# Two-layer trunk with attention, RWKV time mixing and gated feed-forward blocks

A Trainium2 kernel in Tile, and a series of changes to it. Each change is traced through the code, then its result is given.

The kernel keeps the activations `h` in SBUF and runs attention, a gated feed-forward block, an RWKV time-mixing layer and a second feed-forward block over them. Most weights arrive by DMA in `raw` tiles and are split into a high and a low F32R part, and `mm3` forms most products from three TensorE matmuls. Large working tiles share the tag `b` of one pool, for which `NB = 17` stands at the top, and weight pieces take tiles either from there or from `wp`. While the first feed-forward block runs, `keys_ahead` already loads the key weights and the first value weights. Inside `rwkv`, `order()` is traced under `tc.manual_schedule` for PE, DVE and Activation, which keeps the written order on these engines.

## The inputs

The reference program's inputs, by name, type and shape:

~~~text
x: float32 [1, 256, 1024]
norm_mix: float32 [2, 1024]
norm_ffn: float32 [2, 1024]
norm_final: float32 [1024]
attn_w_qkv: float32 [1, 1024, 3072]
attn_w_o: float32 [1, 1024, 1024]
rwkv_mu: float32 [1, 6, 1024]
rwkv_w_rkv: float32 [1, 3, 1024, 1024]
rwkv_w0: float32 [1, 1024]
rwkv_w1: float32 [1, 1024, 64]
rwkv_w2: float32 [1, 64, 1024]
rwkv_a0: float32 [1, 1024]
rwkv_a1: float32 [1, 1024, 64]
rwkv_a2: float32 [1, 64, 1024]
rwkv_g1: float32 [1, 1024, 128]
rwkv_g2: float32 [1, 128, 1024]
rwkv_k_k: float32 [1, 1024]
rwkv_k_a: float32 [1, 1024]
rwkv_r_k: float32 [1, 16, 64]
rwkv_lnx_w: float32 [1, 1024]
rwkv_lnx_b: float32 [1, 1024]
rwkv_w_o: float32 [1, 1024, 1024]
ffn_w_gate: float32 [2, 1024, 2816]
ffn_w_up: float32 [2, 1024, 2816]
ffn_conv_w: float32 [2, 3, 2816]
ffn_conv_b: float32 [2, 2816]
ffn_w_down: float32 [2, 2816, 1024]
~~~

## The kernel

This version passes the check below. Parts that the changes do not touch are left out, as marked.

~~~python
import math
from contextlib import ExitStack, nullcontext
from itertools import chain
import concourse.bass as bass
import concourse.tile as tile
from concourse import mybir
F32 = mybir.dt.float32
F32R = mybir.dt.float32r
I32 = mybir.dt.int32
AF = mybir.ActivationFunctionType
OP = mybir.AluOpType
AX = mybir.AxisListType.X
S, D, H, N, FF = 256, 1024, 16, 64, 2816
KT, FT, C = D // 128, FF // 128, 128
NB = 17
RMS_EPS, LNX_EPS = 1e-6, 64e-5
DEC = math.exp(-0.5)
NEG = -1e30
VEC = {}
_o = 0
for _n, _w in (("mix0", 8), ("mix1", 8), ("ffn0", 8), ("ffn1", 8), ("final", 8), ("mu", 48), ("w0", 8), ("a0", 8),
               ("k_k", 8), ("k_a", 8), ("r_k", 8), ("lnx_w", 8), ("lnx_b", 8), ("cw0", 66), ("cw1", 66),
# ... lines 23 to 25 left out
NVEC = _o
CON = {}
# ... lines 28 to 32 left out
NCON = _o
class Ring:
    def __init__(self, tl, n, width):
        self.tl, self.n, self.w, self.i = tl, n, width, 0
    def next(self):
        i = self.i % self.n
        self.i += 1
        return self.tl[:, i * self.w:(i + 1) * self.w]
def weave(gens, *others):
    gens, others, live = list(gens), list(others), []
    while gens or live or others:
        if gens:
            live.append(gens.pop(0))
        for group in (live, others):
            for g in list(group):
                try:
                    next(g)
                except StopIteration:
                    group.remove(g)
class Trunk:
    def __init__(self, ctx, tc, a):
        self.tc, self.nc, self.a = tc, tc.nc, a
        nc = self.nc
        pool = lambda n, b, **k: ctx.enter_context(tc.tile_pool(name=n, bufs=b, **k))
# ... lines 57 to 62 left out
        self.h = self.cst.tile([128, KT, S], F32, name="h")
        self.con = self.cst.tile([128, NCON], F32, name="con")
        self.vec = self.cst.tile([128, NVEC], F32, name="vec")
        self.eps = self.cst.tile([128, 3], F32, name="eps")
        nc.vector.memset(self.eps[:, 0:1], RMS_EPS)
        nc.vector.memset(self.eps[:, 1:2], LNX_EPS)
    def table(self, func, after):
        self.nc.scalar.activation(self.eps[:, 2:3], after[:, 0:1], func, scale=0.0)
    def b(self, shape, dt=F32, name="b"):
        return self.bp.tile(shape, dt, name=name, tag="b")
    def acc(self, shape):
        return self.psum.tile(shape, F32, name="acc", tag="acc")
    def pt(self, shape):
        return self.psum.tile(shape, F32, name="pt", tag="pt", bufs=2)
    def pu(self, shape):
        return self.psum.tile(shape, F32, name="pu", tag="pu", bufs=2)
    def t1(self, name="t1"):
        return self.wk.tile([128, S], F32, name=name, tag="t1", bufs=6)
    def t2(self, name="t2"):
        return self.wk.tile([128, 2, S], F32, name=name, tag="t2", bufs=3)
    def v(self, name, i):
        o = VEC[name] + i
        return self.vec[:, o:o + 1]
    def c(self, name, lo=0, n=128):
        o = CON[name] + lo
        return self.con[:, o:o + n]
    def raw(self):
        return self.rawp.tile([128, 1024], F32, name="raw")
    def pieces(self, dram, n, own=0, lead=0, after=False, fine=0):
        for i in range(n):
            raw = self.raw()
            t = (self.b if i >= n - own or i < lead else self.wp.tile)([128, 2, 1024], F32R, name="whl")
            w = 512 if i < fine else 1024
            for o in range(0, 1024, w):
                r = raw[:, o:o + w]
                with self.tc.issue_after(self.dma.ins) if after else nullcontext():
                    self.dma = self.nc.sync.dma_start(r, dram[i // 2][:, i % 2 * 1024 + o:i % 2 * 1024 + o + w])
                self.split_act(t[:, 0, o:o + w], t[:, 1, o:o + w], r)
            yield t[:, 0], t[:, 1]
    def split_act(self, hi, lo, src):
        return self.nc.scalar.copy(hi, src), self.nc.vector.tensor_sub(lo, src, hi.bitcast(F32))
    def mm3(self, out, lh, ll, rh, rl, start, stop):
        mm = self.nc.tensor.matmul
        mm(out, lhsT=lh, rhs=rh, start=start, stop=False, skip_group_check=True)
        mm(out, lhsT=lh, rhs=rl, start=False, stop=False, skip_group_check=True)
        mm(out, lhsT=ll, rhs=rh, start=False, stop=stop, skip_group_check=True)
    def begin(self, gname, split=True, tok=False):
        self.g, self.tok = gname, tok
        self.ss = self.wk.tile([128, S], F32, name="ss")
        self.xhi = self.xlo = None
        if split:
            self.xhi = self.b([128, KT, S], F32R, "xhi")
            self.xlo = self.b([128, KT, S], F32R, "xlo")
        self.hg = self.b([128, KT, S], name="hg") if gname == "final" else None
    def finish(self, kt):
        nc, h = self.nc, self.h[:, kt]
        if self.xhi is not None:
            g = self.v(self.g, kt)
            nc.scalar.activation(self.xhi[:, kt], h, AF.Identity, scale=g)
            nc.vector.scalar_tensor_tensor(self.xlo[:, kt], h, g, self.xhi[:, kt].bitcast(F32),
                                           op0=OP.mult, op1=OP.subtract)
        if kt == 0:
            nc.scalar.activation(self.ss, h, AF.Square)
        elif kt < 7 or self.tok:
            sq = self.t1("sq")
            nc.scalar.activation(sq, h, AF.Square)
            nc.vector.tensor_add(self.ss, self.ss, sq)
        else:
            self.s7 = self.wk.tile([128, S], F32, name="s7", bufs=1)
            nc.scalar.activation(self.s7, h, AF.Square)
        if self.hg is not None:
            nc.scalar.activation(self.hg[:, kt], h, AF.Copy, scale=self.v(self.g, kt))
    def rstd_tok(self):
        nc = self.nc
        ps = self.pt([128, 2])
        part = [self.ss] if self.tok else [self.ss, self.s7]
        for t in range(2):
            for i, z in enumerate(part):
                nc.tensor.matmul(ps[:, t:t + 1], lhsT=z[:, t * 128:t * 128 + 128], rhs=self.c("mean", 0, 1),
                                 start=t == i == 0, stop=i == len(part) - 1, skip_group_check=True)
        r = self.wk.tile([128, 2], F32, name="rtok")
        nc.scalar.activation(r, ps, AF.Sqrt, bias=self.eps[:, 0:1])
        nc.vector.reciprocal(r, r)
        return r
    def rstd(self):
        r = self.rstd_tok()
        ps = self.pt([128, S])
        for t in range(2):
            self.nc.tensor.transpose(ps[:, t * 128:t * 128 + 128], r[:, t:t + 1].to_broadcast([128, 128]),
                                     self.c("ident"))
        return ps
# ... lines 154 to 193 left out
    def attention(self, nxt="ffn0"):
        nc = self.nc
        xhi, xlo = self.xhi, self.xlo
        V = self.b([128, 2, D], name="V")
# ... lines 198 to 204 left out
        def unit(g, t):
# ... lines 206 to 217 left out
            if rt is None:
                rt = self.rstd_tok()
                self.table(AF.Exp, rt)
                cs = self.wk.tile([128, 2, 2, 64], F32, name="cs", bufs=1)
# ... lines 222 to 247 left out
        def soft(j):
# ... lines 249 to 253 left out
            for e, o in enumerate(half):
                nc.tensor.matmul(sc[e][:, 1:], lhsT=q[o, 128:], rhs=k[o], start=True, stop=True)
            sm, p = (z.next().rearrange("p (e t) -> p e t", e=2) for z in (smr, pr))
            for e in range(2):
                nc.vector.tensor_add(sm[:, e], sc[e].rearrange("p a b -> p (a b)"), self.c("amask", 0, 384))
            st = self.wk.tile([128, 4, 2, 2], F32, name="st", bufs=4)
# ... lines 260 to 263 left out
            for e in range(2):
                for i, w in enumerate(part):
                    nc.scalar.activation(p[:, e, w], sm[:, e, w], AF.Exp, scale=0.125, bias=st[:, 1, e, i:i + 1],
                                         accum_out=st[:, 2, e, i:i + 1])
            yield
            yield
            nc.vector.reciprocal(st[:, 3], st[:, 2])
            for e in range(2):
# ... lines 272 to 276 left out
                hd = 2 * j + e
                nc.scalar.copy(ptb[hd // 5][:, hd % 5], tp.rearrange("p a b -> p (a b)"))
            if j == H // 2 - 1:
                self.table(AF.Sqrt, p[:, 1])
        def mix(kt):
            po = self.pu([128, S])
            for e in range(2):
                hd, o = 2 * kt + e, slice(64 * e, 64 * e + 64)
                vv = slice(hd * 64, hd * 64 + 64)
                p = ptb[hd // 5][:, hd % 5]
                nc.tensor.matmul(po[o], lhsT=V[:, 0, vv], rhs=p[:, :256], start=True, stop=False,
                                 skip_group_check=True)
                nc.tensor.matmul(po[o, 128:], lhsT=V[:, 1, vv], rhs=p[:, 256:], start=False, stop=True,
                                 skip_group_check=True)
            self.split_act(oh[:, kt], ol[:, kt], po)
            return oh[:, kt], ol[:, kt]
# ... lines 293 to 296 left out
        def early():
            for _ in range(13):
                yield
            for kt in range(4):
                z.append(mix(kt))
                yield
        oh = self.b([128, KT, S], F32R, "oh")
        ol = self.b([128, KT, S], F32R, "ol")
        weave(chain.from_iterable((soft(j), iter(())) for j in range(H // 2)), units, early())
        wo = self.out_proj(self.pieces(self.a["wo0"], KT, own=4), nxt)
        next(wo)
        for kt in range(KT):
            if kt >= 4:
                z.append(mix(kt))
            wo.send(z[kt])
    def ffn(self, l, nxt, split=True, ahead=iter(())):
        nc = self.nc
        xhi, xlo = self.xhi, self.xlo
        rs = self.wk.tile([128, S], F32, name="rs", bufs=1)
        nc.scalar.copy(rs, self.rstd())
        gb = self.b([128, 3, 2, S + 2], name="gb")
        nc.gpsimd.memset(gb[:, :, :, 0:2], 0.0)
        tmp = Ring(self.b([128, 2048], name="ftmp"), 8, 256)
        hh = [(self.b([128, 8, S], F32R, "hh"), self.b([128, 8, S], F32R, "hl")) for _ in range(3)]
        w = self.pieces(self.a[f"wgu{l}"], 2 * FT)
        for f in range(FT):
            ps = self.acc([128, 2, S])
            for u in range(2):
                hi, lo = next(w)
                for kt in range(KT):
                    k = slice(kt * 128, kt * 128 + 128)
# ... lines 328 to 330 left out
            cw = lambda i: self.v(f"cw{l}", f * 3 + i)
            t = tmp.next()
            nc.scalar.activation(t, g[:, 0, 2:], AF.Identity, scale=cw(2), bias=self.v(f"cb{l}", f))
            nc.vector.scalar_tensor_tensor(t, g[:, 0, 1:S + 1], cw(1), t, op0=OP.mult, op1=OP.add)
            nc.vector.scalar_tensor_tensor(t, g[:, 0, 0:S], cw(0), t, op0=OP.mult, op1=OP.add)
            nc.scalar.activation(t, t, AF.Silu)
            nc.vector.tensor_mul(t, t, g[:, 1, 2:])
            self.split_act(hh[f // 8][0][:, f % 8], hh[f // 8][1][:, f % 8], t)
        self.table(AF.Sqrt, t)
        self.begin(nxt, split)
        w = self.pieces(self.a[f"wd{l}"], FT)
        blk = 0
        for fo in range(KT):
            ps = self.acc([128, S])
            for f in range(FT):
                if blk % 8 == 0:
                    hi, lo = next(w)
                    if blk % 16 == 8 and blk >= 16:
                        next(ahead, None)
                k = slice(blk % 8 * 128, blk % 8 * 128 + 128)
                blk += 1
                self.mm3(ps, hi[:, k], lo[:, k], hh[f // 8][0][:, f % 8], hh[f // 8][1][:, f % 8],
                         f == 0, f == FT - 1)
            nc.vector.tensor_add(self.h[:, fo], self.h[:, fo], ps)
            self.finish(fo)
    def keys_ahead(self):
        self.wvs, self.wv = [], self.pieces(self.a["wv"], KT, lead=1, after=True)
        for w in self.pieces(self.a["wk"], KT, own=KT, after=True):
            self.ahead.append(w)
            yield
        self.wvs.append(next(self.wv))
        yield
    def rwkv(self, nxt="ffn1"):
        nc, a, tc = self.nc, self.a, self.tc
        mm = nc.tensor.matmul
        ident, sel = self.c("ident"), self.c("sel", 0, 2)
        headr = self.wk.tile([128, 128], F32R, name="headr", bufs=1)
        nc.gpsimd.tensor_copy(headr, self.c("head"))
        wk = self.ahead
        l1 = self.b([128, 2, KT, 128], name="l1")
        nc.sync.dma_start(l1[:, 0], a["w1a1"])
        nc.sync.dma_start(l1[:, 1], a["g1"])
        l1m = self.b([128, KT, 128], name="l1m")
        for o, n in ((0, 1), (64, 4)):
            m = self.vec[:, VEC["mu"] + n * 8:VEC["mu"] + n * 8 + 8, None]
            nc.vector.tensor_mul(l1m[:, :, o:o + 64], l1[:, 0, :, o:o + 64], m.to_broadcast([128, KT, 64]))
        omk = self.wk.tile([128, KT], F32, name="omk", bufs=1)
        nc.vector.tensor_scalar(omk, self.vec[:, VEC["k_a"]:VEC["k_a"] + KT], -1.0, 1.0, op0=OP.mult, op1=OP.add)
        rs = self.rstd()
        self.table(AF.Sigmoid, rs)
        xn = self.b([128, KT, S + 1], name="xn")
        nc.gpsimd.memset(xn[:, :, 0:1], 0.0)
        xx = self.b([128, KT, S], name="xx")
        def mix(dst, n, kt):
            return nc.vector.scalar_tensor_tensor(dst, xx[:, kt], self.v("mu", n * 8 + kt), xn[:, kt, 1:],
                                                  op0=OP.mult, op1=OP.add)
        def hilo():
            return self.b([128, KT, S], F32R, "mhi"), self.b([128, KT, S], F32R, "mlo")
        def mix2(x, n, kt):
            t = self.t1("mx")
            return mix(t, n, kt), *self.split_act(x[0][:, kt], x[1][:, kt], t)
        pwa, pg = self.pt([128, S]), self.pu([128, S])
        def lora(kt):
            nc.vector.scalar_tensor_tensor(xn[:, kt, 1:], self.h[:, kt], self.v("mix1", kt), rs,
                                           op0=OP.mult, op1=OP.mult)
            nc.vector.tensor_sub(xx[:, kt], xn[:, kt, :S], xn[:, kt, 1:])
            mm(pwa, lhsT=l1[:, 0, kt], rhs=xn[:, kt, 1:], start=kt == 0, stop=False)
            t = self.t1("mx")
            mix(t, 5, kt)
            mm(pwa, lhsT=l1m[:, kt], rhs=xx[:, kt], start=False, stop=kt == 7)
            mm(pg, lhsT=l1[:, 1, kt], rhs=t, start=kt == 0, stop=kt == 7)
        xk = hilo()
        pk = []
        def key(fo, kts):
            f = slice(fo * 128, fo * 128 + 128)
            for kt in kts:
                self.mm3(pk[fo // 2][:, fo % 2], wk[kt][0][:, f], wk[kt][1][:, f], xk[0][:, kt], xk[1][:, kt],
                         kt == 0 and fo % 2 == 0, kt == 7)
        KK = self.b([128, KT, S], name="KK")
        A = self.b([128, KT, S], name="A")
        cm = self.b([128, KT, 2, C + 1], name="cm")
        KE = self.b([128, KT, S], name="KE")
        E2 = self.b([128, KT, 2, C], name="E2")
        E1, E2f = cm, E2.rearrange("p k c t -> p k (c t)")
        Bh, Kt, Kh = A, KK, KE
        xv = hilo()
        l2 = self.b([128, 2, D], name="l2")
        nc.sync.dma_start(l2[:, 0], a["w2a2"])
        nc.sync.dma_start(l2[:, 1], a["g2"])
        lt = self.wk.tile([128, S], F32, name="lt", bufs=1)
        gt = self.wk.tile([128, S], F32, name="gt", bufs=1)
        mid = self.wk.tile([128, KT, 2], F32, name="mid", bufs=1)
        fac = self.wk.tile([128, KT], F32, name="fac", bufs=1)
        two = [slice(2 * p, 2 * p + 2) for p in range(4)]
        def rates(p):
            pw, pa = self.pt([128, 2, S]), self.pu([128, 2, S])
            for e in range(2):
                f = slice((2 * p + e) * 128, (2 * p + e) * 128 + 128)
                mm(pw[:, e], lhsT=l2[:64, 0, f], rhs=lt[:64], start=True, stop=True)
                mm(pa[:, e], lhsT=l2[64:, 0, f], rhs=lt[64:], start=True, stop=True)
            sg = [self.t1("sg") for _ in range(2)]
            for e in range(2):
                fo = 2 * p + e
                nc.scalar.activation(sg[e], pw[:, e], AF.Sigmoid, bias=self.v("w0", fo))
                nc.scalar.activation(A[:, fo], pa[:, e], AF.Sigmoid, bias=self.v("a0", fo))
            return sg
        def decays(p, sg):
            j = two[p]
            for e in range(2):
                fo = 2 * p + e
                for c in range(2):
                    nc.vector.tensor_tensor_scan(cm[:, fo, c, 1:], self.c("ones"), sg[e][:, c * C:c * C + C], 0.0,
                                                 op0=OP.mult, op1=OP.add)
                nc.scalar.activation(KE[:, fo], A[:, fo], AF.Identity, scale=self.v("k_a", fo),
                                     bias=omk[:, fo:fo + 1])
            nc.vector.tensor_copy(mid[:, j], cm[:, j, :, C // 2])
            nc.vector.tensor_sub(cm[:, j], cm[:, j], mid[:, j, :, None].to_broadcast([128, 2, 2, C + 1]))
            nc.vector.tensor_add(fac[:, j], cm[:, j, 0, C], mid[:, j, 1])
        def powers(p):
            j = two[p]
            nc.scalar.activation(E2[:, j], cm[:, j, :, 1:], AF.Exp, scale=DEC)
            nc.scalar.activation(cm[:, j], cm[:, j], AF.Exp, scale=-DEC)
        def rated(p):
            nc.vector.tensor_mul(A[:, two[p]], A[:, two[p]], E2f[:, two[p]])
        def sums(dst, x):
            for e in range(2):
                for tt in range(2):
                    mm(dst[:, tt, 2 * e:2 * e + 2], lhsT=x[:, e, tt * 128:tt * 128 + 128], rhs=sel,
                       start=True, stop=True, skip_group_check=True)
        def spread(ps, r):
            for e in range(4):
                for tt in range(2):
                    mm(ps[e % 2 * 64:e % 2 * 64 + 64, e // 2, tt * 128:tt * 128 + 128],
                       lhsT=r[:, tt, e:e + 1].to_broadcast([128, 64]), rhs=ident, start=True, stop=True,
                       skip_group_check=True)
        sqs, rns = {}, {}
        def square_keys(p):
            nc.scalar.copy(KK[:, two[p]], pk[p])
            sqs[p] = self.t2("sq")
            for e in range(2):
                fo = 2 * p + e
                nc.scalar.activation(sqs[p][:, e], KK[:, fo], AF.Square, scale=self.v("k_k", fo))
        def key_norms(p):
            pn = self.pt([128, 2, 4])
            sums(pn, sqs[p])
            rns[p] = self.wk.tile([128, 2, 4], F32, name="rn")
            nc.scalar.activation(rns[p], pn, AF.Sqrt)
        def rates_of_keys(p):
            nc.vector.tensor_mul(KE[:, two[p]], KE[:, two[p]], KK[:, two[p]])
        def inverse_norms(p):
            nc.vector.tensor_scalar(rns[p], rns[p], 1e-12, None, op0=OP.max)
            nc.vector.reciprocal(rns[p], rns[p])
        def directions(p):
            j = two[p]
            ps = self.pu([128, 2, S])
            spread(ps, rns[p])
            for e in range(2):
                fo = 2 * p + e
                nc.vector.scalar_tensor_tensor(KK[:, fo], KK[:, fo], self.v("k_k", fo), ps[:, e],
                                               op0=OP.mult, op1=OP.mult)
            nc.vector.tensor_mul(A[:, j], A[:, j], KK[:, j])
            kk = KK[:, j].rearrange("p k (c t) -> p k c t", c=2)
            nc.vector.tensor_mul(kk, kk, E1[:, j, :, :C])
        def prod(dst, mask, x, y, q, new):
            ps = [n([128, 4, 128]) for n in new]
            for i in range(4):
                j, t = 2 * q + i // 2, slice(i % 2 * C, i % 2 * C + C)
                for e in range(2):
                    o = slice(64 * e, 64 * e + 64)
                    mm(ps[e][:, i], lhsT=x[o, j, t], rhs=y[o, j, t], start=True, stop=True)
            for e in range(2):
                if mask is None:
                    nc.scalar.copy(dst[e], ps[e])
                else:
                    m = self.c(mask).bitcast(I32)[:, None, :].to_broadcast([128, 4, 128])
                    nc.vector.copy_predicated(dst[e], m, ps[e])
        def at(k, c):
            return k // 4 * 8 + k % 2 * 4 + k // 2 % 2 * 2 + c
        def four(x, q):
            return [x[q // 2][:, i:i + 4] for i in (q % 2 * 8, q % 2 * 8 + 4)]
        def square(zero=True):
            t = [self.b([128, 16, 128], name="sqr") for _ in range(2)]
            if zero:
                for z in t:
                    nc.gpsimd.memset(z, 0.0)
            return t
        TT = square(False)
        VB = self.b([128, 2, D], name="VB")
        vps = {}
        def values(i, h):
            w, kp = i // 4, i % 4
            if kp == 0 and h == 0:
                vps[w] = [self.acc([128, 512]) for _ in range(2)]
            while len(wvs) <= i:
                wvs.append(next(wv))
            hi, lo = wvs[i]
            kt = 2 * kp + h
            f = slice(h * 512, h * 512 + 512)
            for tt in range(2):
                x = slice(tt * 128, tt * 128 + 128)
                self.mm3(vps[w][tt], xv[0][:, kt, x], xv[1][:, kt, x], hi[:, f], lo[:, f], kt == 0, kt == 7)
            if kt == 7:
                for tt in range(2):
                    nc.scalar.copy(VB[:, tt, w * 512:w * 512 + 512], vps[w][tt])
        def half(kt):
            if kt == 0:
                pk.extend(self.acc([128, 2, S]) for _ in range(4))
            for fo in range(KT):
                key(fo, (kt,))
        pend = []
        def mix_a(x, n, kt):
            t = self.t1("mx")
            mix(t, n, kt)
            nc.scalar.copy(x[0][:, kt], t)
            pend.append((x, kt, t))
        def mix_b():
            x, kt, t = pend.pop(0)
            nc.vector.tensor_sub(x[1][:, kt], t, x[0][:, kt].bitcast(F32))
        def mixes(x, n, kts):
            for kt in kts:
                mix_a(x, n, kt)
                while len(pend) > 1:
                    mix_b()
        wv, wvs = self.wv, self.wvs
        rest = range(4, KT)
        def order():
            for kt in range(7):
                lora(kt)
                if kt == 5:
                    mix_a(xk, 2, 0)
            mix_b()
            lora(7)
            nc.scalar.activation(lt[:64], pwa[:64], AF.Tanh)
            nc.scalar.copy(lt[64:], pwa[64:])
            nc.scalar.activation(gt, pg, AF.Sigmoid)
            half(0)
            mixes(xk, 2, (1, 2, 3, 4))
            nc.vector.memset(cm[:, :, :, 0:1], 0.0)
            s0 = rates(0)
            s1 = rates(1)
            half(1)
            mixes(xk, 2, (5,))
            decays(0, s0)
            mixes(xk, 2, (6,))
            decays(1, s1)
            mixes(xk, 2, (7,))
            mix_b()
            s2 = rates(2)
            s3 = rates(3)
            half(2)
            half(3)
            decays(2, s2)
            decays(3, s3)
            self.table(AF.Exp, A[:, 7])
            for p in range(4):
                powers(p)
            nc.scalar.activation(fac, fac, AF.Exp, scale=-DEC)
            self.table(AF.Sqrt, fac)
            key(0, rest)
            key(1, rest)
            square_keys(0)
            rated(0)
            mixes(xv, 3, (0, 1))
            rates_of_keys(0)
            key(2, rest)
            key(3, rest)
            square_keys(1)
            key_norms(0)
            rated(1)
            inverse_norms(0)
            key(4, rest)
            directions(0)
            key(5, rest)
            square_keys(2)
            rates_of_keys(1)
            key_norms(1)
            inverse_norms(1)
            key(6, rest)
            mixes(xv, 3, (2,))
            directions(1)
            key(7, rest)
            square_keys(3)
            rates_of_keys(2)
            rated(2)
            key_norms(2)
            inverse_norms(2)
            mixes(xv, 3, (3,))
            mix_b()
            prod(four(TT, 0), None, Bh, Kt, 0, (self.pt, self.pu))
            values(0, 0)
            directions(2)
            rates_of_keys(3)
            rated(3)
            key_norms(3)
            inverse_norms(3)
            mixes(xv, 3, (4,))
            prod(four(TT, 1), None, Bh, Kt, 1, (self.pt, self.pu))
            values(0, 1)
            directions(3)
            mixes(xv, 3, (5,))
            prod(four(TT, 2), None, Bh, Kt, 2, (self.pt, self.pu))
            values(1, 0)
            mixes(xv, 3, (6, 7))
            mix_b()
            prod(four(TT, 3), None, Bh, Kt, 3, (self.pt, self.pu))
        with tc.manual_schedule(engines={mybir.EngineType.PE, mybir.EngineType.DVE, mybir.EngineType.Activation}):
            order()
        gate = self.wk.tile([128, 3], F32, name="gate", bufs=1)
        ends = (nc.gpsimd.tensor_copy(gate[:, 0:1], KK[:, 6, 0:1]), nc.scalar.copy(gate[:, 1:2], TT[1][:, 0, 0:1]),
                nc.vector.tensor_copy(gate[:, 2:3], rns[3][:, 0, 0:1]))
        late = ExitStack()
        for x in ends:
            late.enter_context(tc.issue_after(x.ins))
        G = self.b([128, KT, S], name="G")
        for p in range(4):
            ps = self.pu([128, 2, S])
            for e in range(2):
                fo = 2 * p + e
                mm(ps[:, e], lhsT=l2[:, 1, fo * 128:fo * 128 + 128], rhs=gt, start=True, stop=True)
            nc.scalar.copy(G[:, 2 * p:2 * p + 2], ps)
        for i in range(3, 2 * KT):
            values(i // 2, i % 2)
        xr = self.b([128, KT, S], name="xr")
        for kt in range(KT):
            mix(xr[:, kt], 0, kt)
        GX = self.b([128, 2, 32, 32], name="GX")
        tm = self.wp.tile([128, 2, 1024], F32, name="whl")[:, 0]
        X = GX[:, 1]
        nc.gpsimd.memset(X, 0.0)
        nc.gpsimd.memset(X.rearrange("p a b -> p (a b)")[:, 0:1024:33], 1.0)
        tg = tm.rearrange("p (a b) -> p a b", b=32)
        for q in range(4):
            r = slice(32 * q, 32 * q + 32)
            nc.scalar.copy(tg[r, :, :16], TT[0][r, :, r].rearrange("p h t -> p t h"))
            nc.vector.tensor_copy(tg[r, :, 16:], TT[1][r, :, r].rearrange("p h t -> p t h"))
        nc.vector.transpose(GX[:, 0], tg)
        for j in range(31):
            n, m = 31 - j, j + 1
            t = tm[:, :n * m].rearrange("p (a b) -> p a b", b=m)
            nc.vector.tensor_mul(t, GX[:, 0, j + 1:, j:j + 1].to_broadcast([128, n, m]),
                                 X[:, j:j + 1, :m].to_broadcast([128, n, m]))
            last = nc.vector.tensor_sub(X[:, j + 1:, :m], X[:, j + 1:, :m], t)
        Rt = self.b([128, KT, 2, C], name="Rt")
        Rtf = Rt.rearrange("p k c t -> p k (c t)")
        nc.gpsimd.memset(Rt[:, :, :, 0:1], 0.0)
        def state():
            PN = self.b([128, 32, 64], name="PN")
            nc.gpsimd.memset(PN, 0.0)
            DT = square()
            for r, o in ((slice(0, 96), 0), (slice(32, 64), 32)):
# ... lines 681 to 683 left out
            for q in range(4):
                r = slice(32 * q, 32 * q + 32)
                nc.scalar.copy(DT[0][r, :, r].rearrange("p h t -> p t h"), td[r, :, :16])
                nc.vector.tensor_copy(DT[1][r, :, r].rearrange("p h t -> p t h"), td[r, :, 16:])
            def corner32(i):
                z = self.pt([128, 16, 32])
                zs = self.t2("zs").rearrange("p a (b c) -> p (a b) c", c=32)
                for hc in range(16):
                    for b0 in (0, 64):
                        r0, r1 = slice(b0, b0 + 32), slice(b0 + 32, b0 + 64)
                        mm(z[r1, hc], lhsT=TT[i][r0, hc, r1], rhs=PN[r0, 16 * i + hc, :32], start=True, stop=True,
                           skip_group_check=True)
                for b0 in (0, 64):
                    r1 = slice(b0 + 32, b0 + 64)
                    nc.scalar.copy(zs[r1], z[r1])
                yield
                q = self.pu([128, 16, 32])
                for hc in range(16):
# ... lines 702 to 711 left out
            def corner64(g):
# ... lines 713 to 715 left out
                for k in range(8):
                    mm(z[64:, k], lhsT=TT[i][:64, g8 + k, 64:], rhs=PN[:64, 8 * g + k], start=True, stop=True,
                       skip_group_check=True)
                nc.scalar.copy(zs[64:], z[64:])
                yield
                q = self.pu([128, 8, 64])
                for k in range(8):
# ... lines 723 to 726 left out
            V = self.b([128, 2, D], name="V")
            for tt in range(2):
                for w in range(2):
                    f = slice(w * 512, w * 512 + 512)
                    v = VB[:, tt, f].rearrange("p (h v) -> p h v", v=64)
                    m = self.wk.tile([128, 8], F32, name="vm")
# ... lines 733 to 739 left out
            mt = Ring(self.b([128, 2048], name="mt"), 4, 512)
            nc.gpsimd.memset(mt.tl, 0.0)
            XS = self.b([128, 2, D], name="XS")
            def mv(q):
                m = [mt.next().rearrange("p (a b) -> p a b", a=4) for _ in range(2)]
                prod(m, "lt", Kh, Kt, q, (self.pt, self.pu))
                yield
                ps = self.pt([128, 2, 4, 64])
                for k in range(4):
                    hs = slice((4 * q + k) * 64, (4 * q + k) * 64 + 64)
                    for c in range(2):
                        mm(ps[:, c, k], lhsT=m[k % 2][:, k // 2 * 2 + c], rhs=V[:, c, hs], start=True, stop=True)
                nc.scalar.copy(XS[:, :, 256 * q:256 * q + 256], ps.rearrange("p c e v -> p c (e v)"))
            weave(mv(q) for q in range(4))
            BK = self.b([128, 2, D], name="BK")
# ... lines 755 to 760 left out
            U = XS
            S1 = self.wk.tile([128, 8, 64], F32, name="S1", bufs=1)
            def solve(c, q):
                ps = self.pt([128, 8, 64])
                for k in range(8):
                    hd = 8 * q + k
                    mm(ps[:, k], lhsT=DT[q][:, at(k, c)], rhs=XS[:, c, hd * 64:hd * 64 + 64], start=True, stop=True)
                nc.scalar.mul(U[:, c, q * 512:q * 512 + 512], ps.rearrange("p a b -> p (a b)"), -1.0)
            def chunks(q):
                solve(0, q)
                yield
                ps = self.pt([128, 4, 64])
                for k in range(8):
# ... lines 774 to 777 left out
                nc.vector.tensor_mul(S1[:, 4 * q:4 * q + 4], ps,
                                     fac[:, 4 * q:4 * q + 4, None].to_broadcast([128, 4, 64]))
                yield
                ps = [new([128, 4, 64]) for new in (self.pt, self.pu)]
                for k in range(8):
# ... lines 783 to 785 left out
                for e in range(2):
                    nc.vector.tensor_add(xs[:, :, e], xs[:, :, e], ps[e])
                yield
                solve(1, q)
            weave(chunks(q) for q in range(2))
            for p in range(4):
                ps = self.acc([128, 2, S])
                for e in range(2):
                    raw = self.raw()
                    nc.sync.dma_start(raw, a["wr"][p][:, e * 1024:e * 1024 + 1024])
                    for kt in range(KT):
                        mm(ps[:, e], lhsT=raw[:, kt * 128:kt * 128 + 128], rhs=xr[:, kt], start=kt == 0, stop=kt == 7)
                nc.scalar.copy(Rtf[:, 2 * p:2 * p + 2], ps)
            for p in range(4):
                j = slice(2 * p, 2 * p + 2)
                nc.vector.tensor_mul(Rt[:, j], Rt[:, j], E1[:, j, :, 1:])
            RK = square()
            for q in range(4):
                prod(four(RK, q), "le", Kh, Rtf, q, (self.acc, self.acc))
            VT = self.b([128, KT, S], name="VT")
            bon = VT
            for p in range(4):
                j = slice(2 * p, 2 * p + 2)
                ps = self.acc([128, 2, S])
                for e in range(2):
                    fo = 2 * p + e
                    for tt in range(2):
                        nc.tensor.transpose(ps[:, e, tt * 128:tt * 128 + 128], VB[:, tt, fo * 128:fo * 128 + 128], ident)
                nc.scalar.copy(VT[:, j], ps)
                t = self.t2("rk")
                for e in range(2):
# ... lines 817 to 819 left out
                th, tl = (self.wk.tile([128, 2, S], F32R, name=n, tag="t2", bufs=3) for n in ("rkh", "rkl"))
# ... lines 821 to 829 left out
            RB = square()
# ... lines 831 to 833 left out
            def outs(b):
                for jj in range(2):
                    for c in range(2):
                        for e in range(2):
                            j = 2 * b + jj
                            hd = 2 * j + e
                            yield (j, c, slice(64 * e, 64 * e + 64), slice(hd * 64, hd * 64 + 64), at(hd % 8, c),
                                   py[b][64 * e:64 * e + 64, jj, c * C:c * C + C], jj == c == 0)
            for b in range(4):
                for j, c, o, hs, i, y, first in outs(b):
                    mm(y, lhsT=V[:, c, hs], rhs=RK[b // 2][:, i], start=first, stop=False, skip_group_check=True)
            for b in range(4):
                for j, c, o, hs, i, y, first in outs(b):
                    if c:
                        mm(y, lhsT=S1[o, j], rhs=Rtf[o, j, C:], start=False, stop=False, skip_group_check=True)
            wo = self.out_proj(self.pieces(a["wo1"], KT, own=4), nxt)
            next(wo)
            YC = self.b([128, KT, S], name="YC")
            zh, zl = self.b([128, KT, S], F32R, "zh"), self.b([128, KT, S], F32R, "zl")
            def norm(b):
                for j, c, o, hs, i, y, _ in outs(b):
                    mm(y, lhsT=U[:, c, hs], rhs=RB[b // 2][:, i], start=False, stop=True, skip_group_check=True)
                j = slice(2 * b, 2 * b + 2)
                y = YC[:, j]
                sq = self.t2("sq")
                nc.scalar.activation(sq, py[b], AF.Square)
                nc.scalar.copy(y, py[b])
                yield
                pv = self.pt([128, 2, 4])
                sums(pv, sq)
                rn = self.wk.tile([128, 2, 4], F32, name="rn4")
                nc.scalar.activation(rn, pv, AF.Sqrt, scale=1.0 / N, bias=self.eps[:, 1:2])
                nc.vector.reciprocal(rn, rn)
                yield
                ps = self.pu([128, 2, S])
                spread(ps, rn)
                nc.vector.tensor_mul(y, y, ps)
                nc.vector.tensor_mul(y, y, G[:, j])
                nc.vector.tensor_add(y, y, bon[:, j])
                self.split_act(zh[:, j], zl[:, j], y)
            weave(norm(b) for b in range(4))
            for j in range(8):
                wo.send((zh[:, j], zl[:, j]))
        with late, tc.issue_after(last.ins):
            state()
    def final(self):
        nc = self.nc
        rs = self.rstd()
        for lo, n in ((0, 2), (2, 2), (4, 2), (6, 1), (7, 1)):
            o = self.hg[:, lo:lo + n]
            nc.vector.tensor_mul(o, o, rs[:, None, :].to_broadcast([128, n, S]))
            nc.sync.dma_start(self.a["out"][:, lo:lo + n], o)
def trunk(tc, a):
    with ExitStack() as ctx:
        t = Trunk(ctx, tc, a)
        t.start()
        t.attention()
        t.ahead = []
        t.ffn(0, "mix1", split=False, ahead=t.keys_ahead())
        t.rwkv()
        t.ffn(1, "final", split=False)
        t.final()
def pack(x, norm_mix, norm_ffn, norm_final, attn_w_qkv, attn_w_o, rwkv_mu, rwkv_w_rkv, rwkv_w0, rwkv_w1, rwkv_w2,
         rwkv_a0, rwkv_a1, rwkv_a2, rwkv_g1, rwkv_g2, rwkv_k_k, rwkv_k_a, rwkv_r_k, rwkv_lnx_w, rwkv_lnx_b,
         rwkv_w_o, ffn_w_gate, ffn_w_up, ffn_conv_w, ffn_conv_b, ffn_w_down):
    import numpy as np
    A = np.asarray
    ca = lambda z: np.ascontiguousarray(z)
# ... lines 902 to 904 left out
    def stationary(w):
        n = A(w).shape[1] // 128
        return A(w).reshape(-1, 128, n, 128).transpose(2, 1, 0, 3)
    def stream(w):
        t = stationary(w)
        return ca(t.reshape(-1, 2, 128, 1024).transpose(0, 2, 1, 3).reshape(-1, 128, 2048))
    def moving(w):
        n = A(w).shape[1] // 512
        return ca(A(w).reshape(2, 4, 128, n, 512).transpose(3, 0, 2, 1, 4).reshape(2 * n, 128, 2048))
# ... lines 914 to 918 left out
    rkv = A(rwkv_w_rkv)[0]
    out["wr"], out["wk"], out["wv"] = stream(rkv[0]), rows(rkv[1]), moving(rkv[2])
    for l in range(2):
        gu = np.stack([stationary(A(ffn_w_gate)[l]), stationary(A(ffn_w_up)[l])], 2)
# ... lines 923 to 949 left out
def kernel(**inputs):
# ... lines 951 to 955 left out
    a = {n: nc.dram_tensor(n, z.shape, mybir.dt.from_np(z.dtype), kind="ExternalInput").ap()
         for n, z in arrays.items()}
    a["out"] = nc.dram_tensor("out", (128, KT, S), F32, kind="ExternalOutput").ap()
    with tile.TileContext(nc) as tc:
        trunk(tc, a)
    r = run_bass_kernel_spmd(nc, [arrays], core_ids=[0])
# ... lines 962 to 964 left out
~~~

## The check

Each version is built for the chip and then run in the instruction-level simulator with its race detector on. The run must end, and the outputs must be finite and agree with the reference within bounds. A version can fail by a data race (a PSUM bank conflict among them), a semaphore race, a deadlock, NaN or inf, wrong values, a read of memory that it has not written, or a refusal by the build. The simulator fills memory that was never written with NaN and refuses most reads of bytes that still belong to an earlier tile. Tile gives a tile its slot at its first write; tiles of one tag take their slots in the order in which the code first writes them, while other ready work may be reordered; a deadlock over slots is found when the kernel is built.

## Change 1, to the kernel above

~~~diff
--- before.py
+++ after.py
@@ -358,8 +358,9 @@
         for w in self.pieces(self.a["wk"], KT, own=KT, after=True):
             self.ahead.append(w)
             yield
-        self.wvs.append(next(self.wv))
-        yield
+        for _ in range(2):
+            self.wvs.append(next(self.wv))
+            yield
     def rwkv(self, nxt="ffn1"):
         nc, a, tc = self.nc, self.a, self.tc
         mm = nc.tensor.matmul
@@ -409,6 +410,7 @@
         KK = self.b([128, KT, S], name="KK")
         A = self.b([128, KT, S], name="A")
         cm = self.b([128, KT, 2, C + 1], name="cm")
+        nc.gpsimd.memset(cm[:, :, :, 0:1], 0.0)
         KE = self.b([128, KT, S], name="KE")
         E2 = self.b([128, KT, 2, C], name="E2")
         E1, E2f = cm, E2.rearrange("p k c t -> p k (c t)")
@@ -565,7 +567,6 @@
             nc.scalar.activation(gt, pg, AF.Sigmoid)
             half(0)
             mixes(xk, 2, (1, 2, 3, 4))
-            nc.vector.memset(cm[:, :, :, 0:1], 0.0)
             s0 = rates(0)
             s1 = rates(1)
             half(1)
@@ -635,12 +636,6 @@
             prod(four(TT, 3), None, Bh, Kt, 3, (self.pt, self.pu))
         with tc.manual_schedule(engines={mybir.EngineType.PE, mybir.EngineType.DVE, mybir.EngineType.Activation}):
             order()
-        gate = self.wk.tile([128, 3], F32, name="gate", bufs=1)
-        ends = (nc.gpsimd.tensor_copy(gate[:, 0:1], KK[:, 6, 0:1]), nc.scalar.copy(gate[:, 1:2], TT[1][:, 0, 0:1]),
-                nc.vector.tensor_copy(gate[:, 2:3], rns[3][:, 0, 0:1]))
-        late = ExitStack()
-        for x in ends:
-            late.enter_context(tc.issue_after(x.ins))
         G = self.b([128, KT, S], name="G")
         for p in range(4):
             ps = self.pu([128, 2, S])
@@ -874,7 +869,7 @@
             weave(norm(b) for b in range(4))
             for j in range(8):
                 wo.send((zh[:, j], zl[:, j]))
-        with late, tc.issue_after(last.ins):
+        with tc.issue_after(last.ins):
             state()
     def final(self):
         nc = self.nc
~~~

The change pulls a second `wv` piece inside `keys_ahead`, moves the zeroing of `cm` column 0 to a GpSimd memset at its declaration, and drops the `gate` copies with their `late` ordering edges. Two things are to be checked: whether `cm`, first written ahead of `xx` and `xk`, leaves the slots that `order()` needs, and whether instructions traced after `order()` stay correct without those edges.

Tag `b` has `NB = 17` slots. Eight `wk` tiles and one `wv` tile hold nine. The second `wv` piece has `i = 1`, outside `i < lead` and `i >= n - own`, so it takes a `wp` tile, and its readers run ahead of those of any later piece. First writes continue with `l1`, `l1m`, `xn`, `cm`, `l2`, `xx` and both `xk` tiles: 9 + 8 = 17 at the first `mix_b()`, so none waits once the `hh` tiles of `ffn` have ended. `lora(7)` then ends `l1` and `l1m`, and `half(0)` to `half(3)` end four `wk` tiles, which leaves 11. `A`, `KE`, `E2`, `KK` and both `xv` tiles make 17, and `key(7, rest)` returns six before `TT`.

Each dropped edge held later instructions behind a copy on its own engine, and nothing reads `gate`. Later reads of `TT`, `KK`, `A` and `cm` still wait for their tracked writers. Slots of a tag still go in order of first write, so work moved forward takes none that `order()` needs. Removing edges adds no link to any circle of waits.

Verdict: it passes the check.

Result: the version passed the check.

## Change 2, on top of change 1

~~~diff
--- before.py
+++ after.py
@@ -354,7 +354,7 @@
             nc.vector.tensor_add(self.h[:, fo], self.h[:, fo], ps)
             self.finish(fo)
     def keys_ahead(self):
-        self.wvs, self.wv = [], self.pieces(self.a["wv"], KT, lead=1, after=True)
+        self.wvs, self.wv = [], self.pieces(self.a["wv"], KT, lead=2, after=True)
         for w in self.pieces(self.a["wk"], KT, own=KT, after=True):
             self.ahead.append(w)
             yield
@@ -410,7 +410,6 @@
         KK = self.b([128, KT, S], name="KK")
         A = self.b([128, KT, S], name="A")
         cm = self.b([128, KT, 2, C + 1], name="cm")
-        nc.gpsimd.memset(cm[:, :, :, 0:1], 0.0)
         KE = self.b([128, KT, S], name="KE")
         E2 = self.b([128, KT, 2, C], name="E2")
         E1, E2f = cm, E2.rearrange("p k c t -> p k (c t)")
@@ -567,6 +566,7 @@
             nc.scalar.activation(gt, pg, AF.Sigmoid)
             half(0)
             mixes(xk, 2, (1, 2, 3, 4))
+            nc.vector.memset(cm[:, :, :, 0:1], 0.0)
             s0 = rates(0)
             s1 = rates(1)
             half(1)
@@ -636,6 +636,7 @@
             prod(four(TT, 3), None, Bh, Kt, 3, (self.pt, self.pu))
         with tc.manual_schedule(engines={mybir.EngineType.PE, mybir.EngineType.DVE, mybir.EngineType.Activation}):
             order()
+        gate = nc.gpsimd.tensor_copy(rns[3][:, 0, 0:1], KK[:, 6, 0:1])
         G = self.b([128, KT, S], name="G")
         for p in range(4):
             ps = self.pu([128, 2, S])
~~~

The change puts the second `wv` piece in the `b` pool, returns the `cm` memset to VectorE inside `order()`, and adds a GpSimd copy from `KK` into `rns[3]`. Two things are to be checked: whether the `b` slots cover both early `wv` tiles until `values` has read them, and whether that copy overwrites `rns[3]` only after `directions(3)` has read it.

After `order()`, the GpSimd copy reads `KK[:, 6, 0:1]`, last written by the product `nc.vector.tensor_mul(kk, kk, E1[:, j, :, :C])` in `directions(3)`. That product follows the reads of `ps`, which follow `spread`, so `rns[3]` has been read when the copy writes it.

Both `wv` pieces have `i < lead` and sit in `b` until `values`. When `mixes(xv, 3, (0, 1))` is reached, `half(3)` has ended `wk[0]` to `wk[3]`. Held are four `wk`, two `wv`, two `xk`, `xn`, `xx`, `l2`, `cm`, `A`, `KE`, `E2` and `KK`, which is 16. The ScalarE copy into `xv[0]` takes the 17th. `mix_b()` then first writes `xv[1]` on VectorE and needs an 18th.

The `wk` and `xk` tiles come free only after `key(7, rest)`. Before it, PE must pass `spread(ps, rns[p])` in `directions(0)`, which needs the reciprocal of `inverse_norms(0)`. That reciprocal stands behind `mix_b()` on VectorE, whose queue the Trainium skill's page "PSUM — Partial Sum Buffer" calls strict FIFO. The other held tiles have readers later still, so the circle closes.

Verdict: it deadlocks.

Result: the version deadlocked.

~~~text
DeadlockException: Deadlock detected!
Tile whl_4208 (needed by I-4210, InstTensorCopy from kernel.py::103) is waiting for a slot of tag 'whl' (without tag= or offset=, a tile's tag is its name) of pool 'wp' (bufs=4); all of that tag's slots are held by whl_4136, whl_4153, whl_4174, whl_4191.
Tile raw_4863 (needed by I-4864, InstDMACopy from kernel.py::791) is waiting for a slot of tag 'raw' (without tag= or offset=, a tile's tag is its name) of pool 'rawp' (bufs=4); all of that tag's slots are held by raw_4207, raw_4224, raw_4841, raw_4851.
[cut]
~~~

## Change 3, on top of change 1

~~~diff
--- before.py
+++ after.py
@@ -354,13 +354,12 @@
             nc.vector.tensor_add(self.h[:, fo], self.h[:, fo], ps)
             self.finish(fo)
     def keys_ahead(self):
-        self.wvs, self.wv = [], self.pieces(self.a["wv"], KT, lead=1, after=True)
+        self.wvs, self.wv = [], self.pieces(self.a["wv"], KT, lead=2, after=True)
         for w in self.pieces(self.a["wk"], KT, own=KT, after=True):
             self.ahead.append(w)
             yield
-        for _ in range(2):
-            self.wvs.append(next(self.wv))
-            yield
+        self.wvs.append(next(self.wv))
+        yield
     def rwkv(self, nxt="ffn1"):
         nc, a, tc = self.nc, self.a, self.tc
         mm = nc.tensor.matmul
~~~

The change raises `lead` to 2 and takes one `wv` piece in `keys_ahead`, so the second is loaded into the `b` pool when `values(1, 0)` asks for it. Two things are to be checked: whether a `b` slot comes free for that piece at its place in `order()`, and whether `cm`, zeroed at its declaration, leaves slots for the first writes of `xx` and `xk`.

The second `wv` piece is now requested by `while len(wvs) <= i:` in `values(1, 0)`, and `1 < lead` sends it to tag `b`. By then `key(7, rest)` has ended the last `wk` tiles and both `xk` tiles, and `values(0, 1)` has ended `wv` piece 0; both calls are written earlier in `order()`. Still held are `E2`, `xn`, `xx`, `l2`, `KK`, `A`, `cm`, `KE`, two `xv` tiles and two `TT` tiles: 12 of `NB = 17`. `TT[1]` was first written by the `prod` just before, so the piece takes a 13th slot with no wait on later code. Its last reader is `values(1, 1)`, and of tag `b` only `G` is first written in between.

At the start of `order()`, `keys_ahead` has left eight `wk` tiles and one `wv` tile. With `l1`, `l1m`, `xn`, `cm` and `l2` that makes 14. `xx` in `lora(0)`, the high `xk` tile in `mix_a(xk, 2, 0)` and the low one in `mix_b()` bring the count to exactly 17, so `lora(7)` is reached and ends `l1` and `l1m`.

Verdict: it passes the check.

Result: the version passed the check.

## Change 4, on top of change 3

~~~diff
--- before.py
+++ after.py
@@ -409,7 +409,6 @@
         KK = self.b([128, KT, S], name="KK")
         A = self.b([128, KT, S], name="A")
         cm = self.b([128, KT, 2, C + 1], name="cm")
-        nc.gpsimd.memset(cm[:, :, :, 0:1], 0.0)
         KE = self.b([128, KT, S], name="KE")
         E2 = self.b([128, KT, 2, C], name="E2")
         E1, E2f = cm, E2.rearrange("p k c t -> p k (c t)")
@@ -566,6 +565,7 @@
             nc.scalar.activation(gt, pg, AF.Sigmoid)
             half(0)
             mixes(xk, 2, (1, 2, 3, 4))
+            nc.vector.memset(cm[:, :, :, 0:1], 0.0)
             s0 = rates(0)
             s1 = rates(1)
             half(1)
@@ -635,6 +635,7 @@
             prod(four(TT, 3), None, Bh, Kt, 3, (self.pt, self.pu))
         with tc.manual_schedule(engines={mybir.EngineType.PE, mybir.EngineType.DVE, mybir.EngineType.Activation}):
             order()
+        gate = nc.gpsimd.tensor_copy(rns[3][:, 0, 0:1], KK[:, 6, 0:1])
         G = self.b([128, KT, S], name="G")
         for p in range(4):
             ps = self.pu([128, 2, S])
~~~

The change returns the `cm` memset to VectorE inside `order()` and adds a GpSimd copy of one `KK` column into `rns[3]` after it. Two things are to be checked: whether the later first write of `cm` keeps an order of `b` slots that `order()` can satisfy with the second `wv` piece, and whether `rns[3]` has no reader left when the copy overwrites it.

`cm` is now first written by VectorE after `mixes(xk, 2, (1, 2, 3, 4))`. Before that, nine weight tiles, `l1`, `l1m`, `xn`, `l2`, `xx` and two `xk` tiles hold 16 of 17 slots. `lora(7)` and `half(0)` stand ahead of the memset and end `l1`, `l1m` and `wk[0]`, so `cm` makes 14. `half(1)` to `half(3)` end three more `wk` tiles, while `A` and `KE` arrive; `E2` and `KK` follow. With both `xv` tiles the count is 5 weights + 2 `xk` + `xn`, `xx`, `l2`, `cm`, `A`, `KE`, `E2`, `KK` + 2 = 17. The second `wv` piece is first written in `values(1, 0)`, after `key(7, rest)` has returned six slots and `TT` has taken two.

`rns[3]` is read by the eight matmuls of `spread` in `directions(3)`; no printed line after `order()` reads it. The copy's source `KK[:, 6, 0:1]` is last written by `nc.vector.tensor_mul(kk, kk, E1[:, j, :, :C])`, which depends on those matmuls through `ps`. The copy therefore runs after every read, and the overwritten value is dead.

Verdict: it passes the check.

Result: the version passed the check.

## Change 5, on top of change 1

~~~diff
--- before.py
+++ after.py
@@ -410,7 +410,6 @@
         KK = self.b([128, KT, S], name="KK")
         A = self.b([128, KT, S], name="A")
         cm = self.b([128, KT, 2, C + 1], name="cm")
-        nc.gpsimd.memset(cm[:, :, :, 0:1], 0.0)
         KE = self.b([128, KT, S], name="KE")
         E2 = self.b([128, KT, 2, C], name="E2")
         E1, E2f = cm, E2.rearrange("p k c t -> p k (c t)")
@@ -567,6 +566,7 @@
             nc.scalar.activation(gt, pg, AF.Sigmoid)
             half(0)
             mixes(xk, 2, (1, 2, 3, 4))
+            nc.vector.memset(cm[:, :, :, 0:1], 0.0)
             s0 = rates(0)
             s1 = rates(1)
             half(1)
@@ -636,6 +636,7 @@
             prod(four(TT, 3), None, Bh, Kt, 3, (self.pt, self.pu))
         with tc.manual_schedule(engines={mybir.EngineType.PE, mybir.EngineType.DVE, mybir.EngineType.Activation}):
             order()
+        gate = nc.gpsimd.tensor_copy(rns[3][:, 0, 0:1], KK[:, 6, 0:1])
         G = self.b([128, KT, S], name="G")
         for p in range(4):
             ps = self.pu([128, 2, S])
~~~

The change moves the zeroing of `cm` column 0 back to VectorE inside `order()` and adds a GpSimd copy from `KK` into `rns[3]` after the manual schedule. Two things are to be checked: whether the `b` slots can be granted in the order of first writes that results, and whether the copy into `rns[3]` follows every read that `directions(3)` makes.

With `lead=1` the first `wv` piece sits in tag `b` and the second in `wp`, so nine weight tiles of `b` are live when `rwkv` begins. First writes then run `l1`, `l1m`, `xn`, `l2`, `xx` and the two `xk` tiles, a total of 16 against `NB = 17` at the first `mix_b()`. `cm` follows on VectorE after `lora(7)` has ended `l1` and `l1m`, and `A` and `KE` come while `half(0)` to `half(3)` end four `wk` tiles; `E2` and `KK` follow. At the low `xv` tile the sum is 4 `wk` + 1 `wv` + 2 `xk` + `xn`, `xx`, `l2` + `cm`, `A`, `KE`, `E2`, `KK` + 2 `xv` = 17. `TT` comes after `key(7, rest)` has returned six.

The copy into `rns[3]` is a write after the reads by `spread(ps, rns[p])`, a tracked dependency on PE. It also reads `KK[:, 6, 0:1]`, whose last writer in `directions(3)` consumes a value formed from the result of that `spread`. No printed line uses `rns[3]` afterwards, so the value left in it reaches nothing.

Verdict: it passes the check.

Result: the version passed the check.

## Change 6, to the kernel above

~~~diff
--- before.py
+++ after.py
@@ -586,6 +586,11 @@
                 powers(p)
             nc.scalar.activation(fac, fac, AF.Exp, scale=-DEC)
             self.table(AF.Sqrt, fac)
+            for kt in range(4):
+                mix2(xv, 3, kt)
+            wvs.append(next(wv))
+            for p in range(4):
+                rated(p)
             key(0, rest)
             key(1, rest)
             square_keys(0)
~~~

The change inserts into `order()`, before `key(0, rest)`, four `mix2` calls on `xv`, one more `next(wv)`, and `rated(p)` for all four pairs. Two things are to be checked: whether each pair of `A` is multiplied by `E2f` exactly once before `prod` reads `Bh`, and whether the `b` slots can be granted with `xv` first written ahead of `KK`.

`rated(p)` computes `A = A * E2f` in place. The new loop runs it for all four pairs, and `rated(0)` to `rated(3)` still stand further down, so every pair is multiplied twice before `prod` reads it from `Bh`, which is `A`. The `xv` values of the four `mix2` calls are written again by `mixes`. Slots hold too: with `xv` ahead of `KK`, 5 weights, 2 `xk`, `xn`, `xx`, `l2`, `cm`, `A`, `KE`, `E2` and 2 `xv` make 16, and `KK` is the 17th.

Applied once, an entry for step s before t carries `exp(DEC * (cm[s + 1] - cm[t]))`, at most 1. The second multiplication brings another `exp(DEC * cm[s + 1])`, with `cm` centred on `C // 2`. With sigmoids of 0.5, steps 96 to 127 give extra exponents of about 10 to 19.4.

The loop `for j in range(31)` chains these entries through `X`. Thirty-one factors sum to an exponent near 450, while fp32 ends at 88.7. To offset this, the products of the unit directions in `KK`, scaled by the rates in `A`, would have to be near 1e-5 each. The products `t`, held in the `whl` tile `tm`, leave the finite range.

Verdict: it produces NaN or inf.

Result: the version produced NaN or inf.

~~~text
NonfiniteError: whl_4276 has 9 nonfinite elements, 0.033967391304347824%
~~~

## Change 7, on top of change 1

~~~diff
--- before.py
+++ after.py
@@ -354,7 +354,7 @@
             nc.vector.tensor_add(self.h[:, fo], self.h[:, fo], ps)
             self.finish(fo)
     def keys_ahead(self):
-        self.wvs, self.wv = [], self.pieces(self.a["wv"], KT, lead=1, after=True)
+        self.wvs, self.wv = [], self.pieces(self.a["wv"], KT, lead=2, after=True)
         for w in self.pieces(self.a["wk"], KT, own=KT, after=True):
             self.ahead.append(w)
             yield
~~~

The change raises `lead` from 1 to 2, so that both `wv` pieces fetched in `keys_ahead` take tiles from the `b` pool. Two things are to be checked: whether the `b` slots hold both pieces beside the `wk` tiles and `hh` while `ffn` still runs, and whether `xk` gets its slots at `mix_a(xk, 2, 0)` with `cm` already holding one.

In `ffn`, `ahead` is called ten times, for `blk` 24 to 168 in steps of 16, so eight `wk` and two `wv` tiles are taken from tag `b`. `gb` and `ftmp` are finished before the down projection, and the six `hh` tiles make 16 of `NB = 17`. The `hh` tiles end with the last matmuls of `ffn`, which need nothing from `rwkv`.

In `rwkv`, ten weight tiles stay. First writes add `l1`, `l1m`, `xn`, `cm` and `l2`, then `xx` in `lora(0)` and the high `xk` tile in `mix_a(xk, 2, 0)`: 17. The first `mix_b()` writes the low `xk` tile on VectorE and needs an 18th.

`l1` and `l1m` come free only after the matmuls of `lora(7)`. Those read `xn[:, kt, 1:]` and `xx[:, kt]` for `kt = 7`, which VectorE computes after `mix_b()`; the Trainium skill's page "PSUM — Partial Sum Buffer" gives that queue as strict FIFO. The first reader of `wk`, `half(0)`, needs the low `xk` tile itself, and the remaining tiles are read later still. No slot can come free, and the build stops.

Verdict: it deadlocks.

Result: the version deadlocked.

~~~text
DeadlockException: Deadlock detected!
Tile whl_4207 (needed by I-4209, InstTensorCopy from kernel.py::103) is waiting for a slot of tag 'whl' (without tag= or offset=, a tile's tag is its name) of pool 'wp' (bufs=4); all of that tag's slots are held by whl_4135, whl_4152, whl_4173, whl_4190.
Tile raw_4862 (needed by I-4863, InstDMACopy from kernel.py::790) is waiting for a slot of tag 'raw' (without tag= or offset=, a tile's tag is its name) of pool 'rawp' (bufs=4); all of that tag's slots are held by raw_4206, raw_4223, raw_4840, raw_4850.
[cut]
~~~
